# A change to a kernel

A Trainium2 kernel in raw Bass. Each change is traced through the code before it is run; then its result is given, and at the end why.

## The inputs

From the reference program:

~~~python
D_MODEL = 1024
BATCH = 1
SEQ = 256
DEPTH = 2
GRID_W = 64
CTX_LEN = 256
N_MIXERS = 2
GLA_HEADS = 4
GLA_DK = D_MODEL // 2
GLA_DV = D_MODEL
GLA_DK_HEAD = GLA_DK // GLA_HEADS
GLA_DV_HEAD = GLA_DV // GLA_HEADS
GLA_LOW_RANK = 16
GLA_GATE_NORM = 16.0
GLA_CHUNK = 64
ROPE_BASE = 10000.0
NA_HEADS = 16
NA_HEAD_DIM = D_MODEL // NA_HEADS
NA_KH = 8
NA_KW = 16
D_FF = 2816
CONV_W = 3
EPS = 1e-6
DEPTH_2 = 1
N_META = 16
D_MIX = D_MODEL
D_HYENA = D_MIX // 2
D_HGRN = D_MIX - D_HYENA
HYENA_ORDER = 2
SHORT_CONV = 3
FILTER_EMB = 33
FILTER_BANDS = (FILTER_EMB - 1) // 2
FILTER_HIDDEN = 64
DECAY_TARGET = 1e-2
FAST_DECAY_PCT = 0.3
SLOW_DECAY_PCT = 1.5
HGRN_HEAD_DIM = 128
HGRN_HEADS = D_HGRN // HGRN_HEAD_DIM
CHUNK = 64
N_GROUPS = 8
EXPERTS_PER_GROUP = 8
N_EXPERTS = N_GROUPS * EXPERTS_PER_GROUP
TOP_K = 2
D_EXPERT = D_MODEL // 2
MOE_BLOCK = 128
D_HYENA_PROJ = (HYENA_ORDER + 1) * D_HYENA
D_HGRN_PROJ = 5 * D_HGRN
D_IN_PROJ = D_HYENA_PROJ + D_HGRN_PROJ
def setup_inputs(seed=0):
    out = dict(first_inputs(seed))
    for name, value in second_inputs(seed + 1).items():
        if name != "x":
            out[name + "_2"] = value
    return out
def setup_inputs(seed=0):
    import zlib
    import numpy as np
    out = dict(_drawn_inputs(seed))
    spreads = {}
    factors = {'norm1_g': 3.395,
     'norm2_g': 3.411,
     'ffn_conv_b': 3.646,
     'gla_a_b': 3.18,
     'gla_norm_g': 5.121,
     'na_rpb': 7.567,
     'conv_b_2': 2.674,
     'filt_freq_2': 6.135,
     'hyena_norm_2': 5.34,
     'lb_fwd_2': 8.0,
     'lb_bwd_2': 8.0,
     'hgrn_norm_2': 6.954,
     'norm_mix_2': 3.166,
     'norm_ffn_2': 4.088,
     'norm_final_2': 5.642}
    for name, (base, spread) in spreads.items():
        noise = np.random.default_rng([zlib.crc32(name.encode()), seed]).standard_normal(out[name].shape)
        drawn = base * np.exp(spread * noise) if base else spread * noise
        out[name] = __import__('jax').numpy.asarray(drawn.astype(out[name].dtype))
    for name, factor in factors.items():
        out[name] = (out[name] * factor).astype(out[name].dtype)
    return out
~~~

## The kernel

This version passes the check below. Parts that the changes do not touch are left out, as marked.

~~~python
from contextlib import ExitStack
import numpy as np
import concourse.bass as bass
from concourse import mybir
F32 = mybir.dt.float32
F32R = mybir.dt.float32r
I32 = mybir.dt.int32
U32 = mybir.dt.uint32
ALU = mybir.AluOpType
ACT = mybir.ActivationFunctionType
AX_X = mybir.AxisListType.X
P = 128
D = 1024
DC = D // P
NT = 256
TT = 512
D_FF = 2816
FC = D_FF // P
HEADS = 4
# ... lines 20 to 22 left out
N_META = 16
T2 = N_META + NT
NFFT = 2 * T2
NF = T2 + 1
HY = 512
HC = HY // P
EMB, HID = 33, 64
NE, NG, EPG = 64, 8, 8
DE = 512
# ... lines 32 to 34 left out
WIN = 32
GE = P // 32
NGRP = NE // GE
EXTRA = (2 * NT - 1) // WIN
MIDDLE = NGRP // 2
KEY = 512
NSLOT = 8
# ... lines 42 to 47 stand in the diff
TTILE = [(0, 128), (128, 128), (256, T2 - 256)]
LATE_T = T2 - 32
# ... lines 50 to 61 left out
KA_N = 4 * 128
KG = {"perm": (0, 128), "cos": (128, 256), "sin": (384, 256), "scan": (640, 512)}
# ... lines 64 to 69 stand in the diff
ADA_AT = [ADA_EARLY + sum(ADA_BATCH[:b]) for b in range(len(ADA_BATCH) + 1)]
def first_block_slabs():
    out = []
    def add(kind, layer, index, kc, w, free, slot, after=None):
# ... lines 74 to 93 left out
    def cycled(kind, frees, order=None):
        wide(kind, [slot() for _ in frees], frees, order)
    ffn(0)
    cycled("na_w_qkv", [("na_q_mm", 4), ("na_q_mm", 8), ("na_k_mm", 4), ("na_k_mm", 8), ("na_v_mm", 8), ("na_v_mm", 16)])
    cycled("na_w_out", [("proj_mm", 12), ("proj_mm", 16)])
# ... lines 99 to 105 stand in the diff
    with ctx:
        def sb(name, shape, dt=F32):
# ... lines 108 to 116 left out
        S = Sems()
        pb = [ctx.enter_context(nc.psum_tensor(f"bank{i}", [P, 512], F32)) for i in range(8)]
# ... lines 119 to 122 left out
        sq = sb("sq", [P, 2, TT])
# ... lines 124 to 127 left out
        one1 = sb("one1", [P, P])
        eps = sb("eps", [P, 1])
# ... lines 130 to 136 left out
        def carve(start=0, tensor=None, limit=None):
            at = [start]
            flat = arena if tensor is None else tensor
            def take(*shape):
                n = int(np.prod(shape))
                v = flat[:, at[0]:at[0] + n]
                at[0] += n
                assert at[0] <= (limit or AW), (at[0], AW)
                if len(shape) == 2:
                    v = v.rearrange("p (a b) -> p a b", b=shape[1])
                if len(shape) == 3:
                    v = v.rearrange("p (a b c) -> p a b c", b=shape[1], c=shape[2])
                return v
            take.at = at
            return take
# ... lines 152 to 154 left out
        ident = ka[:, 0:128]
        in_chunk = [ka[:, 128:256], ka[:, 256:384]]
        striu = ka[:, 384:512]
# ... lines 158 to 193 left out
        def half(w, k):
# ... lines 195 to 220 left out
        zT = xflat[:, 0:DC * NT].rearrange("p (a b) -> p a b", b=NT)
# ... lines 222 to 225 left out
        y_cat, hy_u = t(DC, T2), t(12, T2)
# ... lines 227 to 234 left out
        t0 = carve(0)
# ... lines 236 to 248 left out
        u_tok, yf = t(3, HY), t(6, HY)
        t = carve()
        r_lg, r_t1, r_t2 = t(2, NG + NE), t(2, NE), t(2, NE)
        r_sm, r_oh, r_M = t(20, 2), t(6, 16), t(3, 2, NE)
        r_cnt, r_key, r_gate, r_kg, r_kx = t(7, NE), t(2, 2), t(2, 2), t(2, 2), t(2, 2)
        r_off, r_tab, r_cur, r_T = t(EXTRA), t(EXTRA + 1), t(1), t(4, P)
        assert t.at[0] <= DC * T2
        t = carve(DC * T2)
        z_tok, r_h2 = t(2, D), t(2, D)
        e_xw, y_at = t(2, DC, P), t.at[0]
        y_g = t(2, D)
# ... lines 260 to 269 stand in the diff
        place, place_r, landed, free, owner, count = [], [], [], [], {}, {}
        slot_of = [x[6] for x in slabs]
        for n, (_, _, _, kc, w, f, s, after) in enumerate(slabs):
# ... lines 273 to 294 left out
        e_slot = [arena[:, slot_at[0]:slot_at[0] + 4096], arena[:, slot_at[1]:slot_at[1] + 4096], ring[spec_ring[0]][:, :], hflat,
                  ring[spec_ring[1]][:, :], xflat, ring[out2_ring[0]][:, :], ring[out2_ring[1]][:, :]]
        ones_flat = ones[:, :, :].rearrange("p a b -> p (a b)")
        NINTH = NSLOT
# ... lines 299 to 306 stand in the diff
        block = ctx.enter_context(nc.Block())
# ... lines 308 to 326 left out
        seen = [0, 0]
# ... lines 328 to 341 left out
        def _(sp):
            sp.dma_start(xT[:, :, :], d["xT"].rearrange("p (c t) -> p c t", t=TT)).then_inc(S["xT_in"], 16)
            for n in range(len(slabs)):
                if free[n]:
                    sp.wait_ge(S[free[n][0]], free[n][1])
                if n == out2_slab:
                    sp.wait_ge(S["spec_mm"], 10)
                kc, w = slabs[n][3:5]
                sp.dma_start(place[n], d["slabs"][n, :, 0:kc * w].rearrange("p (c n) -> p c n", n=w)).then_inc(S[landed[n][0]], 16)
            weights = (d["w_gate_2"], d["w_up_2"], d["w_down_2"])
# ... lines 352 to 361 stand in the diff
                if n < NSLOT:
# ... lines 363 to 369 stand in the diff
            sp.wait_ge(S["tables"], 1)
            table = r_tab.bitcast(I32)
            n_extra = sp.value_load(table[0:1, EXTRA:EXTRA + 1], min_val=0, max_val=EXTRA)
            with sp.Fori(0, EXTRA) as j:
                with sp.If(j < n_extra):
                    e = sp.value_load(table[0:1, bass.ds(j, 1)], min_val=0, max_val=NE - 1)
                    sp.wait_ge(S["gu_mm"], GE * MIDDLE)
                    sp.wait_ge(S["down_mm"], GE * MIDDLE)
                    sp.wait_ge(S["x_done"], j + 1)
                    for part in range(3):
                        v = weights[part][bass.ds(e, 1), :, :].rearrange("o p n -> p (o n)")
                        sp.dma_start(e_slot[part], v).then_inc(S["x_in"], 16)
            sp.wait_ge(S["x_done"], n_extra + 1)
            for n in range(3 * GE * MIDDLE, 3 * NE):
                load(n)
            sp.wait_ge(S["out_set"], 1)
            sp.dma_start(out[0:P, :], r_h2[:, 0, :]).then_inc(S["stored"], 16)
            sp.wait_ge(S["stored"], 32)
        @block.gpsimd
        def _(pool):
            for i, n in ((0, 1024), (3, 512)):
                pool.memset(ones[:, i, :], 1.0 / n).then_inc(S["ones_set"], 1)
            pool.memset(one1[:, :], 1.0).then_inc(S["ones_set"], 1)
            pool.memset(ada_sc, 0.0).then_inc(S["zeroed"], 1)
            pool.memset(eps[:, :], EPS).then_inc(S["ones_set"], 1)
# ... lines 395 to 405 left out
                        pool.tensor_tensor(total, sq[:, q0 % 2, 0:T], sq[:, (q0 + 1) % 2, 0:T], ALU.add).then_inc(S["sq_used"], 2)
                    else:
                        pool.wait_ge(S["sq_used"], q0 + c)
                        pool.tensor_tensor(total, total, sq[:, (q0 + c) % 2, 0:T], ALU.add).then_inc(S["sq_used"], 1)
# ... lines 410 to 442 left out
            pool.wait_ge(S["sq_used"], norms["hyena"][0])
# ... lines 444 to 452 left out
            pool.wait_ge(S["o_mm"], A_O + HEADS)
# ... lines 454 to 459 stand in the diff
            def got(n):
                pe.wait_ge(S[landed[n][0]], landed[n][1])
                return place[n]
            def norm_chunk(name, c, chunks, bank, T, n):
# ... lines 464 to 467 left out
                mm(pb[bank][:, 0:T], ON[n], sq[:, (q0 + c) % 2, 0:T], start=c == 0, stop=c == chunks - 1).then_inc(S["sq_used"], 1)
# ... lines 469 to 471 left out
            def residual_norm(name, m, T):
                if m == DC - 1:
                    T = TT if name == "fin" else T
                    pe.wait_ge(S["sq_used"], norms[name][0] + DC - 1)
# ... lines 476 to 529 left out
            def ada_products(g, bank, o):
                w = got(ada_slab(g))
                for c in range(DC):
                    for j in range(4):
                        last = mm(bank[32 * j:32 * j + 32, o:o + P], ada_sc[:, c, :], w[:, c, P * j:P * j + P], start=c == 0, stop=c == DC - 1,
                                  skip_group_check=True)
# ... lines 536 to 687 left out
            for m in range(GLA_AHEAD):
                w = got(FIRST["gla_out"] + m // 4)
                for k in range(6):
                    mm(pb[m][:, :], w[:, k, 128 * (m % 4):128 * (m % 4) + 128], g_qk[:, 4 * (k % 2) + k // 2, :], start=k == 0, stop=False,
                       skip_group_check=True)
# ... lines 693 to 697 left out
            for m in range(DC):
# ... lines 699 to 701 left out
                for k in range(6 if m < GLA_AHEAD else 0, DC):
                    last = mm(pb[m % GLA_AHEAD][:, :], w[:, k, 128 * (m % 4):128 * (m % 4) + 128], g_qk[:, 4 * (k % 2) + k // 2, :], start=k == 0, stop=k == DC - 1,
                              skip_group_check=True)
# ... lines 705 to 747 left out
            def na_out(j):
# ... lines 749 to 758 left out
                for a in range(2):
                    last = mm(pb[j % 2][64 * a:64 * a + 64, 128:256], n_rs[:, (2 * j + a) % 6, 1:2].to_broadcast([P, 64]), ident, start=True, stop=True,
                              skip_group_check=True)
# ... lines 762 to 840 left out
            def head_scores(h):
# ... lines 842 to 846 left out
                for dr in range(2):
                    for tt in range(2):
                        o, t0 = P * (2 * dr + tt), P * tt
# ... lines 850 to 860 left out
                for dr in range(2):
                    for tt in range(2):
                        o, t0 = P * (2 * dr + tt), N_META + P * tt
# ... lines 864 to 874 left out
            def head_out(h):
# ... lines 876 to 881 left out
                for tt in range(2):
# ... lines 883 to 886 left out
                    for i, (c, dr, st) in enumerate(terms):
                        r0 = CH * (c % 2)
                        last = mm(bank[r0:r0 + CH, o:o + P], qe3[:, dr, CH * c:CH * c + CH], q_S[:, st, :], start=False, stop=i == len(terms) - 1,
                                  skip_group_check=True)
# ... lines 891 to 905 left out
            def spectrum(g):
# ... lines 907 to 912 left out
                for a, kt in enumerate(order):
                    r = 32 * (g % 4) if i < 4 else 0
                    rows = slice(r, r + 32) if kt == 2 else slice(0, P)
                    if i < 4:
                        last = mm(bank[:, :], dft_w(i, kt, r0=r), (f_hs if i < 2 else f_hd)[rows, od, kt, :], start=a == 0, stop=a == 2,
                                  skip_group_check=True)
# ... lines 919 to 966 left out
            for od in range(2):
                turn_b, dft_b, inv_b = HY_BANKS[od]
                for c in range(HC):
# ... lines 970 to 975 left out
                    for r in range(4):
                        last = mm(pb[turn_b[2]][32 * r:32 * r + 32, 128 * c:128 * c + 128], hy_u[:, c, LATE_T:T2], ident, start=True, stop=True,
                                  skip_group_check=True)
# ... lines 979 to 981 left out
                def late_tokens():
                    if not od:
                        pe.wait_ge(S["kd_cp"], A_KD + HEADS + 2)
                    for r, (i, ri) in enumerate(FOUR):
                        mm(pb[dft_b[i][ri]][:, :], dft_w(2 * ri + i, 2, r0=32 * r), u_tok[32 * r:32 * r + 32, 2, :], start=True, stop=False,
                           skip_group_check=True)
                def transform(i):
                    if i == 2:
                        pe.wait_ge(S["yf"], 3 * od + 1)
# ... lines 991 to 998 left out
                def back(i):
                    pe.wait_ge(S["yf"], 3 * od + i + 1)
                    m, tiles = (TAIL_M, (4,)) if i == 2 else (P, (i, 2 + i))
                    for c in range(HC):
                        if c == HC - 1 and i == 0 and not od:
                            pe.wait_ge(S["kd_cp"], A_KD + 2 * HEADS)
                        for n in tiles:
                            last = mm(pb[inv_b[c]][:, 0:T2], yf[0:m, n, 128 * c:128 * c + 128], w_inv[0:m, n, :], start=n == 0, stop=n == 4)
                        if i == 2:
                            last.then_inc(S["idft_mm"], 1)
# ... lines 1009 to 1014 left out
                back(1)
# ... lines 1016 to 1059 stand in the diff
                pe.wait_ge(S[name], before + 16 * use)
                return e_slot[s]
            def gather_mm(buf, hf, n):
                for c in range(4):
                    for i in range(2):
                        last = mm(pb[6 + hf][:, P * c:P * c + n], r_h2[:, i, 512 * hf + P * c:512 * hf + P * c + P], r_S[:, buf, i, 0:n],
                                  start=i == 0, stop=i == 1, skip_group_check=True)
                return last
            def sgt_turn(buf, n):
# ... lines 1069 to 1079 stand in the diff
                    last = pe.transpose(pb[2][:, 64 * a:64 * a + 64], e_hid[0:64, b, P * a:P * a + P], ident[0:64, 0:64])
                return last
# ... lines 1082 to 1085 left out
            def down(b, w):
                for a in range(2):
                    for half_ in range(2):
                        for q in range(4):
                            last = mm(pb[3 + b][32 * q:32 * q + 32, 0:256], e_hT[:, b, 64 * a + 32 * half_:64 * a + 32 * half_ + 32],
                                      w(2 * half_ + a, q), start=a + half_ == 0, stop=a + half_ == 2, skip_group_check=True)
                return last
            def combine_mm(buf, k, n):
# ... lines 1094 to 1106 stand in the diff
                    pe.wait_ge(S["z_add"], 4 * (g - 1))
                gather_mm(g % 2, hf, P).then_inc(S["xw_mm"], 1)
            def slots_turned(g):
                pe.wait_ge(S["S_set"], 2 * g + 2)
# ... lines 1111 to 1123 left out
            def expert(e):
                g, j, b = e // GE, e % GE, e % 2
                if j == 0 or e == 1:
                    pe.wait_ge(S["xw_cp0"], g + 1 + min(e, 1))
# ... lines 1128 to 1134 stand in the diff
                    gather(0, 1)
                    slots_turned(0)
# ... lines 1137 to 1188 left out
        def _(act):
# ... lines 1190 to 1195 left out
            def A(out, in_, func, **kw):
                if func in TABLE_OF:
                    tables(TABLE_OF[func])
                return act.activation(out, in_, func, **kw)
# ... lines 1200 to 1223 left out
                    A(o, b, func, **({} if scale is None else {"scale": scale(u)})).then_inc(S[evsem], 1)
# ... lines 1225 to 1302 left out
            def ffn(l, T):
                for i in range(FC):
# ... lines 1305 to 1314 left out
                    A(f_t1[:, i % 4, 0:T], pb[2 * i % 6][:, 0:T], ACT.Identity, bias=col("fcb", FC * l + i),
                      scale=col("fcw", (3 * l + 1) * FC + i)).then_inc(S["ffn_mid"], 1)
# ... lines 1317 to 1575 left out
            for h in range(HEADS):
                act.wait_ge(S["kd_tr"], A_KD + HEADS + 2 * (h // 2) + 2)
                o = 256 * (h % 2)
                A(y_cat[:, HC + h, N_META:T2], pb[6 + h // 2][:, o:o + 256], ACT.Copy, scale=col("hgn", h)).then_inc(S["kd_cp"], 1)
            for od in range(2):
                for i in range(3):
# ... lines 1582 to 1586 left out
                    A(u_tok[:, i, :], pb[HY_BANKS[od][0][i]][:, :], ACT.Copy).then_inc(S["u_cp"], 1)
# ... lines 1588 to 1611 stand in the diff
            def hidden_turned(b):
                return A(e_hT[:, b, :], pb[2][:, 0:P], ACT.Copy)
# ... lines 1614 to 1620 stand in the diff
                    act.wait_ge(S["comb_mm"], 4 * (g - 1))
                A(r_SgT[:, g % 2, :], pb[5][:, 0:256], ACT.Copy).then_inc(S["sgt_cp"], 1)
            def expert(e):
# ... lines 1624 to 1641 left out
                    act.wait_ge(S["comb_mm"], 4 * (g - 1))
# ... lines 1643 to 1650 stand in the diff
            n_extra = act.value_load(r_tab.bitcast(I32)[0:1, EXTRA:EXTRA + 1], min_val=0, max_val=EXTRA)
# ... lines 1652 to 1657 left out
            for e in range(GE * MIDDLE, NE):
                expert(e)
            tables(LOG_EXP)
# ... lines 1661 to 1669 stand in the diff
            act.wait_ge(S["stored"], 32)
        @block.vector
        def _(dve):
            steps = [0]
            w_count = [0]
            def step(ins):
                steps[0] += 1
                ins.then_inc(S["dve_step"], 1)
                dve.wait_ge(S["dve_step"], steps[0])
            TTn, STT, TS = dve.tensor_tensor, dve.scalar_tensor_tensor, dve.tensor_scalar
# ... lines 1680 to 1682 left out
            def norm_mod(name, k, T):
# ... lines 1684 to 1687 left out
                dve.sem_inc(S["norm_done"], 1)
# ... lines 1689 to 2121 left out
            for od in range(2):
                for i in range(3):
                    m = TAIL_F if i == 2 else P
                    dve.wait_ge(S["dft_mm"], 3 * od + i + 1)
                    if od + i:
                        dve.wait_ge(S["yf"], 3 * od + i)
# ... lines 2128 to 2130 left out
                    if od == 1 and i == 0:
                        dve.wait_ge(S["idft_mm"], HC)
# ... lines 2133 to 2145 left out
                    TTn(yi, t0_, t1_, ALU.add).then_inc(S["yf"], 1)
                for c in range(HC):
                    dve.wait_ge(S["idft_mm"], HC * od + c + 1)
# ... lines 2149 to 2151 left out
                    step(STT(out=v, in0=v, scalar=col("skip", HC * od + c), in1=pb[HY_BANKS[od][2][c]][:, 0:T2], op0=ALU.mult, op1=ALU.add))
# ... lines 2153 to 2175 stand in the diff
            gl = r_lg[:, :, 0:NG]
            def b8(x):
                return x.unsqueeze(2).to_broadcast([P, 2, 8])
# ... lines 2179 to 2192 left out
            def by_expert(k, o):
                return TTn(r_M[:, k, :, :].rearrange("p t (g e) -> p t g e", e=8), oh[0].unsqueeze(3).to_broadcast([P, 2, 8, 8]),
                           o.unsqueeze(2).to_broadcast([P, 2, 8, 8]), ALU.mult)
            by_expert(2, oh[3]).then_inc(S["route_M"], 1)
            by_expert(0, oh[1])
# ... lines 2198 to 2212 stand in the diff
                step(dve.reciprocal(sm[6], sm[5]))
                step(TTn(oh[5], oh[5], b8(sm[6]), ALU.mult))
# ... lines 2215 to 2217 left out
                step(TTn(sm[11], sm[7], sm[9], ALU.add))
                step(dve.reciprocal(sm[12], sm[11]))
# ... lines 2220 to 2231 stand in the diff
                    TS(r_Sg[:, buf, i, 0:n], iota[:, 0:n], kk[:, 0, i:i + 1], r_gate[:, 0, i:i + 1], ALU.is_equal, ALU.mult)
                    last = TS(r_T[:, 2 + i, 0:n], iota[:, 0:n], kk[:, 1, i:i + 1], r_gate[:, 1, i:i + 1], ALU.is_equal, ALU.mult)
                step(last)
                return TTn(r_Sg[:, buf, :, 0:n], r_Sg[:, buf, :, 0:n], r_T[:, 2:4, 0:n], ALU.add)
            def chosen(g):
                dve.wait_ge(S["S_set"], 2 * g)
                step(TS(r_kg, r_key, -float(KEY * GE * g), None, ALU.add))
                if g >= 2:
                    dve.wait_ge(S["xw_mm"], 2 * g)
                    dve.wait_ge(S["sgt_mm"], g - 1)
                choose(g % 2, P, r_kg).then_inc(S["S_set"], 1)
                weigh(g % 2, P, r_kg).then_inc(S["S_set"], 1)
# ... lines 2244 to 2250 stand in the diff
                i, hf = k // 2, k % 2
                z = z_tok[:, i, 512 * hf:512 * hf + 512]
# ... lines 2253 to 2279 left out
            def expert(e):
# ... lines 2281 to 2295 left out
                if j == 0 and g >= 2:
# ... lines 2297 to 2308 stand in the diff
                if e == 1:
# ... lines 2310 to 2312 left out
                if e - 2 == EXTRA:
                    dve.sem_inc(S["tables"], 1)
            added(MIDDLE - 1)
            n_extra = dve.value_load(r_tab.bitcast(I32)[0:1, EXTRA:EXTRA + 1], min_val=0, max_val=EXTRA)
            with dve.Fori(0, EXTRA) as j:
                with dve.If(j < n_extra):
# ... lines 2319 to 2322 left out
                    TS(r_kx, r_key, r_cur, None, ALU.subtract).then_inc(S["x_dve"], 1)
                    dve.wait_ge(S["x_dve"], 7 * j + X_KEY)
                    for i in range(2):
                        TS(r_S[:, 1, i, 0:WIN], iota[:, 0:WIN], r_kx[:, 0, i:i + 1], None, ALU.is_equal).then_inc(S["x_one"], 1)
                        TS(r_T[:, i, 0:WIN], iota[:, 0:WIN], r_kx[:, 1, i:i + 1], None, ALU.is_equal).then_inc(S["x_one"], 1)
                        TS(r_Sg[:, 1, i, 0:WIN], iota[:, 0:WIN], r_kx[:, 0, i:i + 1], r_gate[:, 0, i:i + 1], ALU.is_equal, ALU.mult).then_inc(S["x_one"], 1)
                        TS(r_T[:, 2 + i, 0:WIN], iota[:, 0:WIN], r_kx[:, 1, i:i + 1], r_gate[:, 1, i:i + 1], ALU.is_equal, ALU.mult).then_inc(S["x_one"], 1)
                    dve.wait_ge(S["x_one"], 8 * j + 8)
                    TTn(r_S[:, 1, :, 0:WIN], r_S[:, 1, :, 0:WIN], r_T[:, 0:2, 0:WIN], ALU.add)
# ... lines 2332 to 2338 stand in the diff
                    dve.wait_ge(S["x_pe"], 8 * j + X_DOWN)
                    for q in range(4):
                        last = dve.tensor_copy(y_g[0:WIN, 1, 256 * q:256 * q + 256], pb[4][32 * q:32 * q + WIN, 0:256])
# ... lines 2342 to 2350 left out
            for e in range(GE * MIDDLE, NE):
# ... lines 2352 to 2360 stand in the diff
        return np.pad(a, ((0, 0), (0, P - n)))
    parts = {"c2": np.stack([np.reshape(i["c"], (DC, P)), np.reshape(i["c_ctx"], (DC, P))], 1), "n1": i["norm1_g"], "n2": i["norm2_g"],
# ... lines 2363 to 2366 left out
    return np.ascontiguousarray(np.concatenate([c(parts[n], HID if n in ("fb1", "fb2", "ffr") else P) for n, _ in COLS]).T)
# ... lines 2368 to 2376 left out
def constants():
# ... lines 2378 to 2388 left out
    half = P // 2
# ... lines 2390 to 2436 left out
def kernel(**inputs):
# ... lines 2438 to 2443 left out
    w1 = np.asarray(i["gla_a_w1"][0], np.float32)
# ... lines 2445 to 2451 stand in the diff
        a[n] = i[n][0]
# ... lines 2453 to 2461 left out
~~~

## The check

Each version is built for the chip and then run in the instruction-level simulator with its race detector on. The run must end, and the outputs must be finite and agree with the reference within bounds. A version can fail by a data race, a semaphore race, a deadlock, NaN or inf, wrong values, a read of memory that it has not written, or a refusal by the build. The simulator fills memory that was never written with NaN and refuses most reads of bytes that still belong to an earlier tile.

## Change 1, to the kernel above

~~~diff
--- before.py
+++ after.py
@@ -42,6 +42,9 @@
 X_OFF, X_KEY, X_SET, X_XW, X_HID, X_Y, X_Z = range(1, 8)
 X_GATHER, X_GU, X_TURN, X_DOWN = range(1, 5)
 EPS = 1e-6
+Z_LOGITS, Z_TURNED, Z_RANKS, Z_COUNTS, GU_HALF = 2 * DC - 1, 2 * DC + 1, 2 * DC + 2, 2 * DC + 3, 2 * DC + 4
+def Z_ROWS(c):
+    return 2 * c
 LOG_EXP = "natural_log_exp_and_others"
 GATE_NORM = 16.0
 FT = [(0, 128), (128, 128), (256, NF - 256)]
@@ -64,6 +67,7 @@
 KG_N = 1152
 KR = {"desc": (0, 8), "eio": (8, NE), "iota": (8 + NE, P)}
 KR_N = 8 + NE + P
+KN_N = 256 + DC + D
 ADA_N = 6 * D // 512
 ADA_EARLY = 4
 ADA_BATCH = [2, 3, 3, 3, 3, 2, 2, 2]
@@ -99,7 +103,7 @@
     ffn(1)
     cycled("w_in_2", [("hy_mm", 4), ("hy_mm", 8), ("hy_mm", 12), ("hg_mm", 4), ("hg_mm", 8), ("hg_mm", 12), ("hg_v_mm", 6), ("hg_v_mm", 10)],
            [0, 1, 2, 4, 5, 3, 6, 7])
-    cycled("w_out_2", [("proj_mm", 19), ("proj_mm", 20)])
+    cycled("w_out_2", [("proj_mm", 20), ("proj_mm", 24)])
     return out
 def build(nc, d, out):
     ctx = ExitStack()
@@ -260,10 +264,14 @@
         r_S, r_Sg, r_SgT = t(2, 2, P), t(2, 2, P), t(2, 2 * P)
         e_sg, e_hid, e_hT = t(2, 256), t(2, 256), t(2, P)
         n_acc, n_rstd = t(2, 4), t(2, 2)
-        r_h2T = carve(y_at)(DC, NT)
+        z_ch = carve(y_at)(DC, NT)
+        first_xw = [e_xw[:, 0, :, 0:32].rearrange("p (q a) n -> p a q n", a=2)[:, a, :, :] for a in range(2)]
+        first_rows = e_xw[:, 1, 0:2, :].rearrange("p c n -> p (c n)")
+        sq_out = [x.rearrange("p a b -> p (a b)") for x in (e_sg, e_hid)]
         slot_at = [t.at[0], t.at[0] + 4096]
         t = carve(t.at[0] + 2 * 4096)
-        kr, wr, gains, late_free = t(KR_N), t(DC, NG + NE), t(2, D), t(512)
+        kr, wr, gains, late_free = t(KR_N), t(DC, NG + NE), t(KN_N), t(512)
+        gain_rows, gain_cols, gain_out = gains[:, 0:256], gains[:, 256:256 + DC], gains[:, 256 + DC:KN_N]
         def slot(n):
             return ring[n][:, :]
         slabs = first_block_slabs()
@@ -299,8 +307,8 @@
         ninth = [sq[:, 0, :], sq[:, 1, :], rstd[:, :], ones_flat, cols[:, 0:512], late_free, y_g[:, 1, 0:512], y_g[:, 1, 512:1024]]
         def slot_and_use(n):
             return (n, 1) if n < NSLOT else ((n - 1) % NSLOT, (n - 1) // NSLOT + 1)
-        first_free = [("gate_y", 6 * HEADS), ("gate_y", 6 * HEADS), ("yf", 6), ("idft_mm", 2 * HC), ("idft_mm", 2 * HC), ("z_mm", 4),
-                      ("proj_mm", 19), ("proj_mm", 20)]
+        first_free = [("gate_y", 6 * HEADS), ("gate_y", 6 * HEADS), ("yf", 6), ("idft_mm", 2 * HC), ("idft_mm", 2 * HC), ("route_pool", 2),
+                      ("proj_mm", 20), ("proj_mm", 24)]
         e_ring = {2: spec_ring[0], 4: spec_ring[1], 6: out2_ring[0], 7: out2_ring[1]}
         e_in = [(f"slab_in{e_ring[i]}", count[e_ring[i]]) if i in e_ring else (f"expert_in{i}", 0) for i in range(NSLOT)]
         sems = S
@@ -352,10 +360,9 @@
             def load(n):
                 if n == NINTH:
                     sp.wait_ge(S["hyena_y"], HC)
-                    sp.wait_ge(S["n_act"], 4)
                     for i, home in enumerate(ninth):
                         if i == 6:
-                            sp.wait_ge(S["h2_tr"], 5)
+                            sp.wait_ge(S["z_pe"], Z_ROWS(DC))
                         sp.dma_start(home, weights[n % 3][n // 3, :, 512 * i:512 * i + 512]).then_inc(S["xT_in"], 16)
                     return
                 s, use = slot_and_use(n)
@@ -363,7 +370,13 @@
                     sp.wait_ge(S[first_free[n][0]], first_free[n][1])
                 else:
                     o = n - NSLOT - (1 if n <= 2 * NSLOT else 0)
+                    if o == 0:
+                        sp.wait_ge(S["z_pe"], GU_HALF)
+                        sp.dma_start(e_slot[s][:, 0:2048], weights[n % 3][n // 3, :, 0:2048]).then_inc(S["route_in"], 16)
                     sp.wait_ge(S["gu_mm" if o % 3 < 2 else "down_mm"], o // 3 + 1)
+                    if o == 0:
+                        sp.dma_start(e_slot[s][:, 2048:4096], weights[n % 3][n // 3, :, 2048:4096]).then_inc(S[e_in[s][0]], 16)
+                        return
                 sp.dma_start(e_slot[s], weights[n % 3][n // 3, :, :]).then_inc(S[e_in[s][0]], 16)
             for n in range(3 * GE * MIDDLE):
                 load(n)
@@ -454,6 +467,10 @@
             pool.dma_start(kr, d["k_route"]).then_inc(S["route_in"], 16)
             pool.dma_start(wr, d["w_route"].rearrange("(c p) n -> p c n", p=P)).then_inc(S["route_in"], 16)
             pool.dma_start(gains, d["k_gains"]).then_inc(S["route_in"], 16)
+            pool.wait_ge(S["route_in"], 48)
+            pool.tensor_tensor(wr, wr, gain_cols.unsqueeze(2).to_broadcast([P, DC, NG + NE]), ALU.mult).then_inc(S["route_pool"], 1)
+            pool.wait_ge(S["idft_mm"], 2 * HC)
+            pool.tensor_copy(z_ch, zT).then_inc(S["route_pool"], 1)
         @block.tensor
         def _(pe):
             mm = pe.matmul
@@ -1016,44 +1033,47 @@
                 back(2)
             w2 = [got(FIRST["out2"] + hf) for hf in range(2)]
             TH = [(i, hf) for i in range(2) for hf in range(2)]
-            def residual_and_scan(b):
-                i, hf = TH[b]
-                t0 = N_META + P * i
-                for c in range(4):
-                    last = mm(pb[b][:, P * c:P * c + P], zT[:, 4 * hf + c, P * i:P * i + P], ident, start=c == 0, stop=False, skip_group_check=True)
-                last.then_inc(S["z_mm"], 1)
-                for k in range(4, DC):
-                    mm(pb[b][:, :], y_cat[:, k, t0:t0 + P], w2[hf][:, k, :], start=False, stop=False, skip_group_check=True)
-            residual_and_scan(0)
+            z_rows = [[pb[4], pb[7]], [pb[5], pb[1]]]
+            def channels(ct, ks):
+                o = NT * (ct % 2)
+                for k in ks:
+                    if ks[0] == 0 and ct == 0:
+                        pe.wait_ge(S["hyena_y"], k + 1)
+                    last = mm(pb[ct // 2][:, o:o + NT], w2[ct // 4][:, k, P * (ct % 4):P * (ct % 4) + P], y_cat[:, k, N_META:T2],
+                              start=k == 4, stop=k == 3, skip_group_check=True)
+                return last
+            def logits_and_rows(c):
+                pe.wait_ge(S["z_set"], c + 1)
+                mm(pb[6][0:NG + NE, 0:NT], wr[:, c, :], z_ch[:, c, :], start=c == 0, stop=c == DC - 1, skip_group_check=True).then_inc(S["z_pe"], 1)
+                for i in range(2):
+                    last = pe.transpose(z_rows[i][c // 4][:, P * (c % 4):P * (c % 4) + P], z_ch[:, c, P * i:P * i + P], ident)
+                last.then_inc(S["z_pe"], 1)
+            for ct in range(2):
+                channels(ct, range(4, DC))
             norm_sum("hyena", HC, 3, T2, 512)
-            for b in range(1, 4):
-                if b == 3:
+            for ct in range(2, DC):
+                if ct == 6:
                     pe.wait_ge(S["rstd_ready"], norms["hyena"][1] + 1)
-                residual_and_scan(b)
-            pe.wait_ge(S["hyena_y"], HC)
-            for b, (i, hf) in enumerate(TH):
-                t0 = N_META + P * i
-                for k in range(4):
-                    last = mm(pb[b][:, :], y_cat[:, k, t0:t0 + P], w2[hf][:, k, :], start=False, stop=k == 3, skip_group_check=True)
-                last.then_inc(S["proj_mm"], 1)
-            for b, (i, hf) in enumerate(TH):
-                pe.wait_ge(S["h2_set"], b + 6)
-                for c in range(4):
-                    last = pe.transpose(pb[4 + b][:, P * c:P * c + P], r_h2[:, i, 512 * hf + P * c:512 * hf + P * c + P], ident)
-                last.then_inc(S["h2_tr"], 1)
-            pe.wait_ge(S["route_in"], 48)
+                channels(ct, range(4, DC))
+            for ct in range(DC):
+                channels(ct, range(4)).then_inc(S["proj_mm"], 1)
+                if ct == 1:
+                    pe.wait_ge(S["route_pool"], 1)
+                if ct >= 3 and ct % 2:
+                    logits_and_rows(ct - 3)
+                    logits_and_rows(ct - 2)
+            for c in range(DC - 2, DC):
+                logits_and_rows(c)
+            pe.wait_ge(S["n_act"], 4)
             for i in range(2):
-                pe.wait_ge(S["h2T_act"], i + 1)
-                pe.wait_ge(S["h2T_dve"], i + 1)
-                for c in range(DC):
-                    last = mm(pb[0][:, 72 * i:72 * i + 72], r_h2T[:, c, P * i:P * i + P], wr[:, c, :], start=c == 0, stop=c == DC - 1)
-            last.then_inc(S["h2_tr"], 1)
+                last = pe.transpose(pb[6][:, 256 + 72 * i:256 + 72 * i + 72], r_T[0:NG + NE, i, :], ident[0:NG + NE, 0:NG + NE])
+            last.then_inc(S["z_pe"], 1)
             pe.wait_ge(S["route_M"], 1)
-            mm(pb[1][:, 0:128].rearrange("p (t e) -> p t e", e=NE), striu, r_M[:, 2, :, :], start=True, stop=False, skip_group_check=True)
-            mm(pb[1][:, 64:128], one1[:, :], r_M[:, 2, 0, :], start=False, stop=True, skip_group_check=True).then_inc(S["h2_tr"], 1)
+            mm(pb[0][:, 0:128].rearrange("p (t e) -> p t e", e=NE), striu, r_M[:, 2, :, :], start=True, stop=False, skip_group_check=True)
+            mm(pb[0][:, 64:128], one1[:, :], r_M[:, 2, 0, :], start=False, stop=True, skip_group_check=True).then_inc(S["z_pe"], 1)
             for j in range(2):
-                last = mm(pb[2][:, 0:64], one1[:, :], r_M[:, 2, j, :], start=j == 0, stop=j == 1)
-            last.then_inc(S["h2_tr"], 1)
+                last = mm(pb[2][:, 0:64], one1[:, :], r_M[:, 2, j, :], start=j == 0, stop=j == 1, skip_group_check=True)
+            last.then_inc(S["z_pe"], 1)
             def arrived(n):
                 s, use = slot_and_use(n)
                 name, before = e_in[s]
@@ -1069,11 +1089,13 @@
                 for i in range(2):
                     last = pe.transpose(pb[5][0:n, P * i:P * i + P], r_Sg[:, buf, i, 0:n], ident)
                 return last
-            def gate_up(b, x, w):
+            def gate_up(b, x, w, half=False):
                 for c in range(DC):
                     for q in range(4):
                         last = mm(pb[b][32 * q:32 * q + 32, 0:256], x[:, c, :], w[q // 2][:, c, 256 * (q % 2):256 * (q % 2) + 256],
                                   start=c == 0, stop=c == DC - 1, skip_group_check=True)
+                    if half and c == DC // 2 - 1:
+                        last.then_inc(S["z_pe"], 1)
                 return last
             def hid_turn(b):
                 for a in range(2):
@@ -1094,13 +1116,18 @@
                 i, hf = TH[k]
                 return mm(pb[(5, 6, 7, 5)[k]][:, :], r_SgT[0:n, buf, P * i:P * i + P], y_g[0:n, buf, 512 * hf:512 * hf + 512], start=True, stop=True)
             def gather_first():
-                pe.wait_ge(S["S_set"], 1)
-                for hf in range(2):
-                    for c in range(4):
-                        for i in range(2):
-                            last = mm(pb[3 + hf][:, P * c:P * c + 32], r_h2[:, i, 512 * hf + P * c:512 * hf + P * c + P], r_S[:, 0, i, 0:32],
-                                      start=i == 0, stop=i == 1, skip_group_check=True)
-                    last.then_inc(S["xw_mm"], 1)
+                pe.wait_ge(S["z_set"], DC + 1)
+                pe.wait_ge(S["h2_set"], 4)
+                for i in range(2):
+                    for q in range(4):
+                        last = mm(pb[3][32 * q:32 * q + 32, 0:256], r_S[:, 0, i, 0:32], r_h2[:, i, 256 * q:256 * q + 256], start=i == 0, stop=i == 1,
+                                  skip_group_check=True)
+                last.then_inc(S["xw_mm"], 1)
+                pe.wait_ge(S["z_set"], DC + 2)
+                for a in range(2):
+                    last = pe.transpose(pb[3][:, 256 + P * a:256 + P * a + P], first_rows[:, P * a:P * a + P], ident)
+                last.then_inc(S["xw_mm"], 1)
+                pe.wait_ge(S["n_act"], 13)
             def gather(g, hf):
                 pe.wait_ge(S["S_set"], 2 * g + 1)
                 if g >= 2:
@@ -1128,7 +1155,9 @@
                     pe.wait_ge(S["xw_cp1"], g + 1 + min(e, 1))
                 if e >= 2:
                     pe.wait_ge(S["hid"], e - 1)
-                gate_up(b, e_xw[:, g % 2, :, 32 * j:32 * j + 32], [arrived(3 * e + part).rearrange("p (c n) -> p c n", n=DE) for part in range(2)])\
+                if e == 3:
+                    pe.wait_ge(S["route_in"], 64)
+                gate_up(b, e_xw[:, g % 2, :, 32 * j:32 * j + 32], [arrived(3 * e + part).rearrange("p (c n) -> p c n", n=DE) for part in range(2)], e == 0)\
                     .then_inc(S["gu_mm"], 1)
                 if e == 0:
                     gather(0, 0)
@@ -1588,24 +1617,35 @@
             squares("hyena", HC, lambda c: hy_u[:, c, :], ("hy_z", HC, 1))
             root_factor("hyena", HC, 3, T2)
             tables(LOG_EXP)
-            for b in range(4):
-                i, hf = b // 2, b % 2
-                act.wait_ge(S["h2_set"], b + 1)
-                if b == 0:
-                    act.wait_ge(S["sq_used"], seen[0])
-                if b >= 2:
-                    act.wait_ge(S["n_act"], b - 1)
-                A(sq[:, hf, :], z_tok[:, i, 512 * hf:512 * hf + 512], ACT.Square, accum_out=n_acc[:, 0, b:b + 1]).then_inc(S["n_act"], 1)
-            act.wait_ge(S["h2_set"], 5)
-            A(n_rstd[:, 0, :], n_rstd[:, 0, :], ACT.Ln, bias=eps[:, 0:1], scale=1.0 / D).then_inc(S["n_act"], 1)
-            act.wait_ge(S["n_act"], 5)
+            z_rows = [[pb[4], pb[7]], [pb[5], pb[1]]]
+            def row_squares(hf):
+                for i in range(2):
+                    A(sq_out[i], z_rows[i][hf][:, :], ACT.Square, accum_out=n_acc[:, 0, 2 * hf + i:2 * hf + i + 1]).then_inc(S["n_act"], 1)
+            act.wait_ge(S["z_pe"], Z_ROWS(4))
+            row_squares(0)
+            act.wait_ge(S["n_act"], 2)
+            A(n_acc[:, 1, 0:2], n_acc[:, 0, 0:2], ACT.Identity, bias=eps[:, 0:1], scale=1.0 / D).then_inc(S["n_act"], 1)
+            act.wait_ge(S["z_pe"], Z_LOGITS)
+            A(r_T[0:NG + NE, 0:2, :], pb[6][0:NG + NE, 0:NT].rearrange("p (a n) -> p a n", n=P), ACT.Copy).then_inc(S["n_act"], 1)
+            act.wait_ge(S["z_pe"], Z_ROWS(DC))
+            row_squares(1)
+            act.wait_ge(S["n_act"], 6)
+            for i in range(2):
+                A(n_rstd[:, 0, i:i + 1], n_acc[:, 0, 2 + i:3 + i], ACT.Ln, bias=n_acc[:, 1, i:i + 1], scale=1.0 / D).then_inc(S["n_act"], 1)
+            act.wait_ge(S["n_act"], 8)
             A(n_rstd[:, 0, :], n_rstd[:, 0, :], ACT.Exp, scale=-0.5).then_inc(S["n_act"], 1)
+            act.wait_ge(S["n_act"], 9)
             for i in range(2):
-                act.wait_ge(S["h2_tr"], 2 * i + 1)
-                A(r_h2T[:, 0:4, P * i:P * i + P], pb[4 + 2 * i][:, :].rearrange("p (c n) -> p c n", n=P), ACT.Copy).then_inc(S["h2T_act"], 1)
+                for hf in range(2):
+                    A(r_h2[:, i, 512 * hf:512 * hf + 512], z_rows[i][hf][:, :], ACT.Copy, scale=n_rstd[:, 0, i:i + 1]).then_inc(S["h2_set"], 1)
             for i in range(2):
-                act.wait_ge(S["r_diff"], i + 1)
-                A(r_oh[:, 4 + i, :], r_oh[:, 4 + i, :], ACT.Exp).then_inc(S["r_exp"], 1)
+                for hf in range(2):
+                    A(z_tok[:, i, 512 * hf:512 * hf + 512], z_rows[i][hf][:, :], ACT.Copy).then_inc(S["n_act"], 1)
+            act.wait_ge(S["r_diff"], 2)
+            for k in range(2):
+                for i in range(2):
+                    v = r_oh[:, 4 + k, 8 * i:8 * i + 8]
+                    A(v, v, ACT.Exp, scale=n_rstd[:, 0, i:i + 1]).then_inc(S["r_exp"], 1)
             tables(ACT.Silu)
             def silu(b):
                 return A(e_sg[0:64, b, :], pb[b][0:64, 0:256], ACT.Silu)
@@ -1614,7 +1654,9 @@
             def gathered(g):
                 act.wait_ge(S["xw_mm"], 2 * g + 3)
                 n0 = 0 if g else 32
-                A(e_xw[:, g % 2, 0:4, n0:P], pb[6][:, :].rearrange("p (c n) -> p c n", n=P)[:, :, n0:P], ACT.Copy).then_inc(S["xw_cp0"], 1)
+                for c in range(4):
+                    last = A(e_xw[:, g % 2, c, n0:P], pb[6][:, P * c + n0:P * c + P], ACT.Copy, scale=gain_cols[:, c:c + 1])
+                last.then_inc(S["xw_cp0"], 1)
             def slots_turned(g):
                 act.wait_ge(S["sgt_mm"], g + 1)
                 if g >= 2:
@@ -1643,8 +1685,8 @@
                 for q in range(2):
                     A(y_g[32 * j:32 * j + 32, g % 2, 256 * q:256 * q + 256], pb[3 + b][32 * q:32 * q + 32, 0:256], ACT.Copy).then_inc(S["y_act"], 1)
             act.sem_inc(S["x_done"], 1)
-            act.wait_ge(S["xw_mm"], 1)
-            A(e_xw[:, 0, 0:4, 0:32], pb[3][:, :].rearrange("p (c n) -> p c n", n=P)[:, :, 0:32], ACT.Copy).then_inc(S["xw_cp0"], 1)
+            act.wait_ge(S["xw_mm"], 2)
+            A(first_xw[0], pb[3][:, 256:256 + P].rearrange("p (q n) -> p q n", n=32), ACT.Copy).then_inc(S["xw_cp0"], 1)
             for e in range(GE * MIDDLE):
                 expert(e)
             act.wait_ge(S["tables"], 1)
@@ -1661,9 +1703,9 @@
             for i in range(2):
                 act.wait_ge(S["z_add"], 4 * NGRP - 2 + 2 * i)
                 A(r_h2[:, i, :], z_tok[:, i, :], ACT.Square, accum_out=n_acc[:, 1, i:i + 1]).then_inc(S["n_act"], 1)
-                act.wait_ge(S["n_act"], 7 + 3 * i)
+                act.wait_ge(S["n_act"], 14 + 3 * i)
                 A(n_rstd[:, 1, i:i + 1], n_acc[:, 1, i:i + 1], ACT.Ln, bias=eps[:, 0:1], scale=1.0 / D).then_inc(S["n_act"], 1)
-                act.wait_ge(S["n_act"], 8 + 3 * i)
+                act.wait_ge(S["n_act"], 15 + 3 * i)
                 A(n_rstd[:, 1, i:i + 1], n_rstd[:, 1, i:i + 1], ACT.Exp, scale=-0.5).then_inc(S["n_act"], 1)
             act.wait_ge(S["out_set"], 2)
             act.dma_start(out[P:2 * P, :], r_h2[:, 1, :]).then_inc(S["stored"], 16)
@@ -2153,23 +2195,14 @@
                     TTn(v, v, hy_u[:, 4 * (od + 1) + c, :], ALU.mult).then_inc(S["hy_z"], 1)
             dve.wait_ge(S["hy_z"], 2 * HC)
             norm_plain("hyena", T2, HC, lambda c: y_cat[:, c, :], lambda c: hy_u[:, c, :], lambda c: col("hyn", c), "hyena_y")
-            for b in range(4):
-                i, hf = b // 2, b % 2
-                dve.wait_ge(S["proj_mm"], 2 * DC + b + 1)
-                dve.tensor_copy(z_tok[:, i, 512 * hf:512 * hf + 512], pb[b][:, :]).then_inc(S["h2_set"], 1)
-            dve.wait_ge(S["n_act"], 4)
-            TTn(n_rstd[:, 0, :], n_acc[:, 0, 0:4:2], n_acc[:, 0, 1:4:2], ALU.add).then_inc(S["h2_set"], 1)
+            dve.wait_ge(S["route_pool"], 2)
+            for ct in range(DC):
+                dve.wait_ge(S["proj_mm"], 2 * DC + ct + 2 - ct % 2)
+                v = z_ch[:, ct, :]
+                TTn(v, v, pb[ct // 2][:, NT * (ct % 2):NT * (ct % 2) + NT], ALU.add).then_inc(S["z_set"], 1)
             dve.wait_ge(S["route_in"], 48)
-            dve.wait_ge(S["n_act"], 6)
-            for b in range(4):
-                i, o = b // 2, 512 * (b % 2)
-                STT(out=r_h2[:, i, o:o + 512], in0=z_tok[:, i, o:o + 512], scalar=n_rstd[:, 0, i:i + 1], in1=gains[:, 0, o:o + 512],
-                    op0=ALU.mult, op1=ALU.mult).then_inc(S["h2_set"], 1)
-            for i in range(2):
-                dve.wait_ge(S["h2_tr"], 2 * i + 2)
-                dve.tensor_copy(r_h2T[:, 4:8, P * i:P * i + P], pb[5 + 2 * i][:, :].rearrange("p (c n) -> p c n", n=P)).then_inc(S["h2T_dve"], 1)
-            dve.wait_ge(S["h2_tr"], 5)
-            step(dve.tensor_copy(r_lg, pb[0][:, 0:144].rearrange("p (t e) -> p t e", e=NG + NE)))
+            dve.wait_ge(S["z_pe"], Z_TURNED)
+            step(dve.tensor_copy(r_lg, pb[6][:, 256:400].rearrange("p (t e) -> p t e", e=NG + NE)))
             desc = kr[:, 0:8].unsqueeze(1).to_broadcast([P, 2, 8])
             sm = [r_sm[:, i, :] for i in range(20)]
             oh = [r_oh[:, i, :].rearrange("p (t e) -> p t e", e=8) for i in range(6)]
@@ -2198,15 +2231,15 @@
             step(by_expert(1, oh[2]))
             TTn(oh[4], gl, b8(sm[0]), ALU.subtract).then_inc(S["r_diff"], 1)
             TTn(oh[5], oh[5], b8(sm[4]), ALU.subtract).then_inc(S["r_diff"], 1)
-            dve.wait_ge(S["h2_tr"], 6)
+            dve.wait_ge(S["z_pe"], Z_RANKS)
             eio, iota = kr[:, 8:8 + NE], kr[:, 8 + NE:8 + NE + P]
-            step(TTn(r_t2, pb[1][:, 0:128].rearrange("p (t e) -> p t e", e=NE), eio.unsqueeze(1).to_broadcast([P, 2, NE]), ALU.add))
+            step(TTn(r_t2, pb[0][:, 0:128].rearrange("p (t e) -> p t e", e=NE), eio.unsqueeze(1).to_broadcast([P, 2, NE]), ALU.add))
             ranks = r_T[:, 0:2, :].rearrange("p k (t e) -> p k t e", e=NE)
             step(TTn(ranks, r_t2.unsqueeze(1).to_broadcast([P, 2, 2, NE]), r_M[:, 0:2, :, :], ALU.mult))
             step(dve.tensor_reduce(r_key, ranks, AX_X, ALU.add))
             cnt = r_cnt[:, 0, :]
             def gates():
-                dve.wait_ge(S["r_exp"], 2)
+                dve.wait_ge(S["r_exp"], 4)
                 step(dve.tensor_reduce(sm[2], oh[4], AX_X, ALU.add))
                 step(dve.reciprocal(sm[3], sm[2]))
                 step(dve.tensor_reduce(sm[5], oh[5], AX_X, ALU.add))
@@ -2220,12 +2253,12 @@
                 step(TTn(sm[12], sm[12], sm[3], ALU.mult))
                 step(TTn(r_gate[:, 0, :], sm[12], sm[7], ALU.mult))
                 step(TTn(r_gate[:, 1, :], sm[12], sm[9], ALU.mult))
-            def choose(buf, n, kk):
+            def choose(buf, n, kk, n0=0):
                 for i in range(2):
-                    last = TS(r_T[:, i, 0:n], iota[:, 0:n], kk[:, 1, i:i + 1], None, ALU.is_equal)
+                    last = TS(r_T[:, i, n0:n], iota[:, n0:n], kk[:, 1, i:i + 1], None, ALU.is_equal)
                 step(last)
                 for i in range(2):
-                    last = STT(out=r_S[:, buf, i, 0:n], in0=iota[:, 0:n], scalar=kk[:, 0, i:i + 1], in1=r_T[:, i, 0:n], op0=ALU.is_equal, op1=ALU.add)
+                    last = STT(out=r_S[:, buf, i, n0:n], in0=iota[:, n0:n], scalar=kk[:, 0, i:i + 1], in1=r_T[:, i, n0:n], op0=ALU.is_equal, op1=ALU.add)
                 return last
             def weigh(buf, n, kk):
                 for i in range(2):
@@ -2244,7 +2277,8 @@
             def gathered(g):
                 dve.wait_ge(S["xw_mm"], 2 * g + 4)
                 n0 = 0 if g else 32
-                dve.tensor_copy(e_xw[:, g % 2, 4:8, n0:P], pb[7][:, :].rearrange("p (c n) -> p c n", n=P)[:, :, n0:P]).then_inc(S["xw_cp1"], 1)
+                TTn(e_xw[:, g % 2, 4:8, n0:P], pb[7][:, :].rearrange("p (c n) -> p c n", n=P)[:, :, n0:P],
+                    gain_cols[:, 4:8].unsqueeze(2).to_broadcast([P, 4, P - n0]), ALU.mult).then_inc(S["xw_cp1"], 1)
             def hidden(b):
                 return TTn(e_hid[0:64, b, :], e_sg[0:64, b, :], pb[b][64:128, 0:256], ALU.mult)
             def combined(k):
@@ -2297,12 +2331,16 @@
                     dve.wait_ge(S["comb_mm"], 4 * (g - 1))
                 for q in range(2, 4):
                     dve.tensor_copy(y_g[32 * j:32 * j + 32, g % 2, 256 * q:256 * q + 256], pb[3 + b][32 * q:32 * q + 32, 0:256]).then_inc(S["y_dve"], 1)
-            choose(0, P, r_key).then_inc(S["S_set"], 1)
+            choose(0, 32, r_key).then_inc(S["z_set"], 1)
+            step(choose(0, P, r_key, 32))
+            dve.sem_inc(S["S_set"], 1)
+            dve.wait_ge(S["xw_mm"], 1)
+            TTn(first_rows, pb[3][:, 0:256], gain_rows, ALU.mult).then_inc(S["z_set"], 1)
             dve.wait_ge(S["xw_mm"], 2)
-            dve.tensor_copy(e_xw[:, 0, 4:8, 0:32], pb[4][:, :].rearrange("p (c n) -> p c n", n=P)[:, :, 0:32]).then_inc(S["xw_cp1"], 1)
+            dve.tensor_copy(first_xw[1], pb[3][:, 256 + P:512].rearrange("p (q n) -> p q n", n=32)).then_inc(S["xw_cp1"], 1)
             gates()
             weigh(0, P, r_key).then_inc(S["S_set"], 1)
-            dve.wait_ge(S["h2_tr"], 7)
+            dve.wait_ge(S["z_pe"], Z_COUNTS)
             step(dve.tensor_copy(cnt, pb[2][:, 0:NE]))
             for e in range(GE * MIDDLE):
                 expert(e)
@@ -2332,7 +2370,8 @@
                     TTn(r_Sg[:, 1, :, 0:WIN], r_Sg[:, 1, :, 0:WIN], r_T[:, 2:4, 0:WIN], ALU.add).then_inc(S["x_dve"], 1)
                     dve.wait_ge(S["x_pe"], 8 * j + X_GATHER)
                     for hf in range(2):
-                        dve.tensor_copy(e_xw[:, 1, 4 * hf:4 * hf + 4, 0:WIN], pb[6 + hf][:, :].rearrange("p (c n) -> p c n", n=P)[:, :, 0:WIN])
+                        TTn(e_xw[:, 1, 4 * hf:4 * hf + 4, 0:WIN], pb[6 + hf][:, :].rearrange("p (c n) -> p c n", n=P)[:, :, 0:WIN],
+                            gain_cols[:, 4 * hf:4 * hf + 4].unsqueeze(2).to_broadcast([P, 4, WIN]), ALU.mult)
                     dve.tensor_copy(r_SgT[0:WIN, 1, :], pb[5][0:WIN, 0:256]).then_inc(S["x_dve"], 1)
                     dve.wait_ge(S["x_act"], 2 * j + 1)
                     hidden(1).then_inc(S["x_dve"], 1)
@@ -2352,9 +2391,9 @@
                 expert(e)
             added(NGRP - 1)
             for i in range(2):
-                dve.wait_ge(S["n_act"], 9 + 3 * i)
+                dve.wait_ge(S["n_act"], 16 + 3 * i)
                 dve.wait_ge(S["z_add"], 4 * NGRP - 2 + 2 * i)
-                STT(out=r_h2[:, i, :], in0=z_tok[:, i, :], scalar=n_rstd[:, 1, i:i + 1], in1=gains[:, 1, :], op0=ALU.mult, op1=ALU.mult).then_inc(S["out_set"], 1)
+                STT(out=r_h2[:, i, :], in0=z_tok[:, i, :], scalar=n_rstd[:, 1, i:i + 1], in1=gain_out, op0=ALU.mult, op1=ALU.mult).then_inc(S["out_set"], 1)
 def channel_columns(i):
     def c(a, n=P):
         a = np.asarray(a, np.float32).reshape(-1, n)
@@ -2445,7 +2484,8 @@
     a["gla_aw1"] = by_partition(np.concatenate([w1[0], np.zeros_like(w1[0]), w1[1]], 1)[None])[0]
     a["metaT"] = i["meta_tokens_2"].T
     a["cols"] = channel_columns(i)
-    a["k_gains"] = np.tile(np.stack([i["norm_ffn_2"][0], i["norm_final_2"]])[None], (P, 1, 1))
+    a["k_gains"] = np.concatenate([np.repeat(i["norm_ffn_2"][0].reshape(4, 256), 32, 0), i["norm_ffn_2"][0].reshape(DC, P).T,
+                                   np.tile(i["norm_final_2"][None], (P, 1))], 1)
     a["na_bias"] = bias_windows(i["na_rpb"][0])
     a["w_route"] = np.concatenate([i["w_router_group_2"][0], i["w_router_expert_2"][0].reshape(D, NE)], 1)
     for n in _FIRST:
~~~

### Trace

1. Hunks in diff order.
- Constants: `z_pe` marks 15, 17, 18, 19, 20; `KN_N` = 1288; `w_out_2` slabs free at `proj_mm` 20 and 24.
- Arena: `z_ch` replaces `r_h2T`; `first_xw`, `first_rows`, `sq_out` are views; `gains` shrinks from 2048 to 1288.
- `first_free`: the `xflat` slot goes to `route_pool` 2.
- SP: ninth weight drops `n_act` 4 and waits `z_pe` 16 for `y_g`; load n=9 is split, with its first half on `route_in`.
- Pool: scales `wr`, copies `zT` into `z_ch`.
- PE: `channels` into banks 0 to 3; `logits_and_rows` into banks 6, 4, 7, 5, 1; ranks move to bank 0; `gate_up` gets a half signal; `gather_first` uses bank 3.
- ACT: squares, logits copy, `r_h2`, `z_tok`, scaled exponentials, gain on the gathered copy.
- DVE: residual adds into `z_ch`, logits from bank 6, `choose` split at 32, gains in gathers, new `n_act` counts.
- Host: `k_gains` becomes [128, 1288].

2. Do the `z_pe` marks count correctly? `logits_and_rows` adds 2 per c, with the logits increment of c=7 being number 15 (`Z_LOGITS`) and its rows 16. The logits transposes give 17, ranks 18, counts 19, the half signal 20. All five constants agree.

3. Is the split load safe? n=9 gives o = 9-8-1 = 0, s = 0, use = 2. The half signal comes at c=3, q=3, when columns 0:2048 of slot 0 (c 0..3 of 512) have been consumed; MATMULs complete in program order by the Trainium skill's TensorE page. The first half goes on `route_in` 48 to 64, and `if e == 3: pe.wait_ge(S["route_in"], 64)` covers it. The second half gives `e_in[0]` its second 16, which `arrived(9)` awaits. Can the fourth DMA meet a wait for 48? It starts after `z_pe` 20, and PE has by then passed `route_pool` 1, which Pool posts only after 48. Closed.

4. Does the ninth load still find its homes free? `sq`, `rstd`, `ones` and `cols` belong to the hyena norm, and `hyena_y` HC follows it; the row squares now write `e_sg` and `e_hid`. `y_g[:, 1]` is `z_ch` channels 4..7, last read by the rows of c=7, hence `Z_ROWS(DC)` = 16. `late_free` moves down inside the old `gains` range. Closed for the printed users.

5. Pool: `wr` is read after `route_in` 48 and PE waits `route_pool` 1 at ct=1, before the first logits at ct=3. `z_ch` is copied after `idft_mm` 8, and DVE waits `route_pool` 2. Whether other tensors lie at `z_ch` then depends on omitted carve lines. Host shapes: repeat of (4,256) gives 128 x 256, the transpose 128 x 8, the tile 128 x 1024; the sum is 1288.

6. `channels`, by hand. Bank ct//2, column o = 256*(ct%2).
- `for ct in range(2): channels(ct, range(4, DC))`.
- ct=0: k=4 with `start=k == 4` true, bank 0 columns 0:256; k=5,6,7 accumulate. The scan partial for channels 0..127 now sits there, with its group still open.
- ct=1: k=4, start true, bank 0 columns 256:512; k=5,6,7 accumulate.
- ct=2,3 do the same in bank 1, ct=4,5 in bank 2, ct=6,7 in bank 3.
- Only afterwards does `for ct in range(DC): channels(ct, range(4))` run k=0..3 with start false.

Does ct=1's start harm ct=0's open group? The Trainium skill's PSUM page says that a first matmul clears the written bits over the whole 2 KiB bank on the quadrants it writes, whichever columns it addresses. Here M is 128, so all four quadrants are cleared. Columns 0:256 keep their data, but their bits are clear.

7. Resuming ct=0: k=0 has start false on columns 0:256 with clear bits. It overwrites the partial instead of adding; it sets the bits, and k=1,2,3 add. The result is the k 0..3 sum only. For ct=1, nothing clears its bits after its own start, since the resumed ct=0 matmuls carry no start; its eight terms survive. The middle pair ct=4,5 behaves alike: ct=5's start in bank 2 clears ct=4's bits. In the last pair, ct=7 clears ct=6's. Channels of ct 0, 2, 4, 6 lose `y_cat` chunks 4..7, the scan half.

Could an intervening write restore the bits? Between the two passes in banks 0, 1 and 2 no printed matmul does so. In bank 3 the norm sum precedes ct=6, which waits for `rstd_ready`. `skip_group_check=True` only suppresses a check. The removed code used one start per bank, `start=c == 0`, and let the other columns overwrite on clear bits, which fits the same rule.

8. Does the loss reach the output? DVE does `TTn(v, v, pb[ct // 2][...], ALU.add)` on `z_ch`; the transposes carry it to `z_tok` and `r_h2`, and the logits read it as well. Four of eight channel chunks lack half of the mixer output in the residual, the routing and the final norm. The lost operand is the `y_cat` half written with `scale=col("hgn", h)`; the `hgrn_norm_2` input is scaled by 6.954, so there is no reason to treat it as negligible. Every value stays finite.

9. Bank conflicts in the new section. DVE waits `proj_mm` 16+ct+2-ct%2, so both halves of a bank are complete before the add. Rows of c=4 go to bank 1 after `z_set` 5, past the reads of ct=2,3. Bank 6 transposes wait `n_act` 4, after the ACT copy. Closed.

10. Logits in bank 6 accumulate over c with one start. The transposes between go to banks 4, 7, 5, 1, so no bits of bank 6 are cleared. `r_T` lies in the `y_cat` area and is written at `z_pe` 15, after `z_set` 8 and thus after all `channels` reads.

11. `n_act`: squares 2, Identity 3, logits copy 4, squares 6, Ln 8, Exp 9, `z_tok` copies 13. Final Square, Ln, Exp give 14, 15, 16, then 17, 18, 19; the waits 14+3i, 15+3i, 16+3i match. `gather_first` waits 13 before banks 5 to 7 are reused. Its accumulations in bank 3 per quadrant are independent, and the transposes at 256: come after `z_set` 10, past the DVE read. `r_exp` reaches 4 as `gates` expects.

12. Weighing. The waits traced close, and no printed line shows a race or cycle. The second start in each shared bank drops the even tile's partial sum on every schedule, without an error. The forecast is a run that ends with finite but wrong outputs.

Verdict before the run: it gives wrong values (chance of passing: 4 in 100).

### Result

The version failed with a data race.

~~~text
PsumBankConflict: PSUM bank conflict (core 0): Activation READ(bank3) and the earlier DVE READ(bank3) both use PSUM bank 3, partitions 0-31, and nothing orders them: the earlier instruction is DVE instruction #998 and engine Activation is only synchronized with DVE instructions through #997.
Prior Instruction I-18369 : DVE TensorCopy wait:S[xw_mm]>=2 out=[dt.float32@s_arena_set+6400:[[25080, 128], [256, 4], [1, 32]]] in=[dt.float32@bank3_set+384:[[512, 128], [1, 128]]]  update:S[xw_cp1]++1
Current Instruction I-15508 : ACT Activation wait:S[xw_mm]>=2 out=[dt.float32@s_arena_set+6272:[[25080, 128], [256, 4], [1, 32]]] in=[dt.float32@bank3_set+256:[[512, 128], [1, 128]], 0, 1, 0] func=ActivationFunctionType.Copy  update:S[xw_cp0]++1
~~~

## Trying a fix

Activation instruction I-15508, reading bank 3 columns 256:384 for `first_xw[0]`, is the current one. The earlier DVE instruction I-18369 (#998) reads columns 384:512 of that bank for `first_xw[1]`. Both wait only for `xw_mm` >= 2, so on partitions 0-31 the two engines may use one bank at once; Activation knows DVE only through #997. The change set this off by putting both halves, formerly in banks 3 and 4, into bank 3. A repair can put the halves into separate banks or order the copies. ACT waiting for `xw_cp1` >= 1 does so and keeps the layout; DVE reaches its copy without needing ACT's. Later shared reads in `pb[3 + b]` use different quadrants. Separately, steps 6 and 7 hold: the odd tile's `start=k == 4` clears the even tile's bits, so one start per bank is needed.

~~~diff
--- before.py
+++ after.py
@@ -1041,5 +1041,5 @@
                         pe.wait_ge(S["hyena_y"], k + 1)
                     last = mm(pb[ct // 2][:, o:o + NT], w2[ct // 4][:, k, P * (ct % 4):P * (ct % 4) + P], y_cat[:, k, N_META:T2],
-                              start=k == 4, stop=k == 3, skip_group_check=True)
+                              start=k == 4 and ct % 2 == 0, stop=k == 3, skip_group_check=True)
                 return last
             def logits_and_rows(c):
@@ -1687,4 +1687,5 @@
             act.sem_inc(S["x_done"], 1)
             act.wait_ge(S["xw_mm"], 2)
+            act.wait_ge(S["xw_cp1"], 1)
             A(first_xw[0], pb[3][:, 256:256 + P].rearrange("p (q n) -> p q n", n=32), ACT.Copy).then_inc(S["xw_cp0"], 1)
             for e in range(GE * MIDDLE):
~~~

DVE's increment of `xw_cp1` completes its bank 3 read before ACT's begins, and PE already waits for both copies before expert 0. No cycle appears: that DVE copy needs only the transposes. Each even tile's start clears its whole bank, so the odd tile overwrites first and both partial sums survive. The remaining risk is another overlap in left-out carve or semaphore lines that the first message hid, which weighs moderately. Chance of passing: 82 in 100.

The patched version stopped with an error in the simulator.

~~~text
RuntimeError: Attempt to update semaphore #128 route_in but it's being used by a software dma
~~~

### A second try, on top of the first

The first fault is gone: the simulator now gets past the bank 3 copies and stops at a fault they hid. The values are still unchecked. The message says that semaphore #128, `route_in`, belongs to a software DMA when something else updates it. Pool issues the loads of `kr`, `wr` and `gains` on `route_in`, 48 in all, by software descriptor generation. The change then has SP issue the first half of load n=9 with `.then_inc(S["route_in"], 16)`, a hardware DMA, after `z_pe` 20. The finished counts do not help, since the mixed ownership is refused; step 3 checked only the counts. One repair is a semaphore that SP alone uses, awaited in full at `e == 3`. Putting both halves on `e_in[0]` would shift later uses of slot 0. No other printed semaphore mixes Pool and SP loads.

~~~diff
--- before.py
+++ after.py
@@ -373,5 +373,5 @@
                     if o == 0:
                         sp.wait_ge(S["z_pe"], GU_HALF)
-                        sp.dma_start(e_slot[s][:, 0:2048], weights[n % 3][n // 3, :, 0:2048]).then_inc(S["route_in"], 16)
+                        sp.dma_start(e_slot[s][:, 0:2048], weights[n % 3][n // 3, :, 0:2048]).then_inc(S["half_in"], 16)
                     sp.wait_ge(S["gu_mm" if o % 3 < 2 else "down_mm"], o // 3 + 1)
                     if o == 0:
@@ -1157,5 +1157,5 @@
                     pe.wait_ge(S["hid"], e - 1)
                 if e == 3:
-                    pe.wait_ge(S["route_in"], 64)
+                    pe.wait_ge(S["half_in"], 16)
                 gate_up(b, e_xw[:, g % 2, :, 32 * j:32 * j + 32], [arrived(3 * e + part).rearrange("p (c n) -> p c n", n=DE) for part in range(2)], e == 0)\
                     .then_inc(S["gu_mm"], 1)
~~~

SP's half load now counts 0 to 16 on its own semaphore, and PE waits for 16 before expert 3; `route_in` stays at 48 with Pool as sole issuer. The change added `z_pe`, `z_set` and `route_pool` with no printed declaration, so a new name likely works, and it dropped four semaphores, so the total should fit. Wrong values or a later race in left-out lines remain possible. Chance of passing: 85 in 100.

The patched version passed the check.

The run confirms that the three mended faults together no longer fail; no chip ran the patched version. No run tested the start hunk alone. The patch cures both reported faults: the first ACT copy now starts only after the DVE copy has completed, and `route_in` is left to Pool's loads. The new semaphore changes no order of loads and reads, since PE's wait for `route_in` 64 already counted the half load in full. That hunk meets the simulator's rule, and no run shows that a chip would fail without it. "step 3 checked only the counts" is false: it also checked when the columns were consumed. That a new name works and fits was a guess at left-out lines, which the run bore out.

## Why change 1 failed

The deciding rule is in the Trainium skill's PSUM page: two engines must not access one bank and quadrant together, reads included and disjoint columns no excuse. The removed code released ACT at `xw_mm` 1 and DVE at `xw_mm` 2. Neither wait ordered one read after the other; separate banks protected them.

The second fault has its own rule: the simulator refuses an update from elsewhere to a semaphore that a software DMA uses. Pool's DMAs are software-generated and SP's are hardware-generated. Before the change, only Pool's loads incremented `route_in` in the printed lines.

A chip would be harmed when the two bank 3 reads overlap, which is likely as one increment releases both: the skill reports `PSUM_COLLISION` and mostly wrong data for ACT and VectorE reads of one bank and quadrant. This kernel on a chip was not run.

The trace in hindsight. Step 11 stopped too soon. It followed bank 3 to "the transposes at 256: come after `z_set` 10, past the DVE read" and stopped at the writer. It never listed the readers released by `xw_mm` 2. Step 1 also left both new `first_xw` reads out, and step 9 closed bank conflicts without visiting them. The two waits `act.wait_ge(S["xw_mm"], 2)` and `dve.wait_ge(S["xw_mm"], 2)`, each followed by a bank 3 read, showed the fault.

Step 3 asked whether the fourth DMA could meet a wait for 48, but not who issues it. `pool.dma_start(gains, d["k_gains"])` and the first `sp.dma_start` of load n=9 name `route_in` from two different engines, and the second run stopped there.

Steps 6 and 7 found a third fault, which the skill supports: the odd tile's start clears the even tile's bits. The patched version removes it with `start=k == 4 and ct % 2 == 0`. Its wrong values were never seen in a run, since the bank conflict was reported instead. Step 12's claim that no printed line shows a race is false, and so is its forecast of a run that ends: the race detector stopped the run.

To carry over. When a change brings accesses of two engines into one PSUM bank, two reads included, check for every quadrant they share that a wait orders one access after the other; disjoint columns do not separate them. When it adds a DMA or another increment to an existing semaphore, check the counts and also whether a software DMA uses that semaphore.
